# A change to a kernel

A Trainium2 kernel in Tile. Each change is traced through the code before it is run; then its result is given, and at the end why.

## The inputs

From the reference program:

~~~python
D_MODEL = 1024
BATCH = 1
SEQ = 256
DEPTH = 2
CTX_LEN = 256
GRID_W = 64
HEAD_DIM = 64
ROPE_BASE = 10000.0
EPS = 1e-6
CHUNK = 128
D_RET = D_MODEL // 2
D_MLSTM = D_MODEL // 2
H_RET = D_RET // HEAD_DIM
H_MLSTM = D_MLSTM // HEAD_DIM
CONV_W = 3
AB_IN = 4 * D_RET + 4 * D_MLSTM + 4 * H_MLSTM
AB_SPLITS = tuple(int(s) for s in np.cumsum([D_RET] * 4 + [D_MLSTM] * 4))
H_ATTN = D_MODEL // HEAD_DIM
H_KV = 4
GQA_G = H_ATTN // H_KV
WINDOW = 128
BLK = 128
ATTN_IN = D_MODEL + 2 * H_KV * HEAD_DIM
D_FF = ((8 * D_MODEL // 3 + 255) // 256) * 256
N_MIXERS = 2
N_LAYERS_A = (DEPTH + 1) // 2
N_LAYERS_B = DEPTH // 2
N_MOD = 6
MLA_HEADS = 16
Q_LORA = 512
KV_LORA = 256
QK_NOPE = 64
QK_ROPE = 32
V_HEAD = 64
ROPE_THETA = 10000.0
Q_BLOCK = 128
MASK_VALUE = -1e30
GDN_HEADS = 8
GDN_DK = 128
GDN_DV = 128
CONV_K = 4
CHUNK_2 = 64
D_FF_2 = 2816
N_EXPERTS = 8
TOP_K = 2
D_FF_EXPERT = 1408
MLA_IN = Q_LORA + KV_LORA + QK_ROPE
_drawn_inputs = setup_inputs
def setup_inputs(seed=0):
    out = dict(first_inputs(seed))
    for name, value in second_inputs(seed + 1).items():
        if name != "x":
            out[name + "_2"] = value
    return out
def setup_inputs(seed=0):
    import zlib
    import numpy as np
    out = dict(_drawn_inputs(seed))
    spreads = {}
    factors = {'norm_w': 3.653,
     'ret_norm_w': 6.27,
     'mlstm_conv_b': 8.0,
     'mlstm_norm_w': 8.0,
     'attn_q_norm_w': 8.0,
     'attn_k_norm_w': 8.0,
     'attn_sink': 8.0,
     'norm_mix_2': 2.932,
     'mla_q_norm_2': 7.936,
     'mla_kv_norm_2': 3.218,
     'gdn_out_norm_2': 10.787,
     'norm_ffn_2': 8.0}
    for name, (base, spread) in spreads.items():
        noise = np.random.default_rng([zlib.crc32(name.encode()), seed]).standard_normal(out[name].shape)
        drawn = base * np.exp(spread * noise) if base else spread * noise
        out[name] = __import__('jax').numpy.asarray(drawn.astype(out[name].dtype))
    for name, factor in factors.items():
        out[name] = (out[name] * factor).astype(out[name].dtype)
    return out
~~~

## The kernel

This version passes the check below. Parts that the changes do not touch are left out, as marked.

~~~python
import itertools
import math
from contextlib import ExitStack
import numpy as np
import concourse.bass as bass
import concourse.tile as tile
from concourse import mybir
F32 = mybir.dt.float32
FR = mybir.dt.float32r
I32 = mybir.dt.int32
U32 = mybir.dt.uint32
AF = mybir.ActivationFunctionType
# ... lines 13 to 15 left out
P = 128
D = 1024
KD = 8
SEQ = 256
EPS = 1e-6
RSQRT_MAGIC = 1597463007.0
RAW_BUFS = 8
LOOK = 3
WBUFS = 4
# ... lines 25 to 30 stand in the diff
PI32 = 3.1415925
def _cols(a):
    return np.asarray(a).reshape(-1, P).T
def _rep(a):
    a = np.asarray(a).reshape(1, -1)
    return np.broadcast_to(a, (P, a.shape[1]))
def _wblock(w, k0, kn, c0, cn):
    b = w[k0 * P:(k0 + kn) * P, c0:c0 + cn]
    return b.reshape(kn, P, cn).transpose(1, 0, 2).reshape(P, kn * cn)
def _gu(w, k0, kn, g0, u0, n):
    g = w[k0 * P:(k0 + kn) * P, g0:g0 + n].reshape(kn, P, n)
    u = w[k0 * P:(k0 + kn) * P, u0:u0 + n].reshape(kn, P, n)
# ... lines 43 to 48 stand in the diff
    while n < dff:
        s = min(256, dff - n)
        if s == 256:
            t += [_gu(w, 0, 4, n, dff + n, 256), _gu(w, 4, 4, n, dff + n, 256)]
        else:
# ... lines 54 to 60 left out
def _pack_ab_in(w):
# ... lines 62 to 64 left out
    g = np.zeros((D, P), w.dtype)
    for q, ty in enumerate((0, 2, 1, 3)):
        g[:, 32 * q:32 * q + 8] = w[:, 4096 + 8 * ty:4096 + 8 * ty + 8]
    return (feat(0) + feat(512) + feat(1536) + feat(3584) + tok(1024) + [_wblock(g, 0, 8, 0, P)]
            + feat(2048) + feat(2560) + tok(3072))
def host_packs(i):
# ... lines 71 to 78 stand in the diff
    w = f["ffn_w_in"][0]
    p["ffn0_in"] = [_gu(w, 0, 8, P * j, 2816 + P * j, P) for j in range(22)]
    w = f["ffn_w_out"][0]
    p["ffn0_out"] = [_wblock(w, 11 * fh + k0, kn, 512 * n, 512)
                     for fh in range(2) for n in range(2) for k0, kn in FF0_SPLITS]
    w = f["attn_w_in"][0]
    p["attn_in"] = [_wblock(w, 4 * kh, 4, 512 * n, 512) for n in (2, 0, 1) for kh in range(2)]
    w = f["attn_w_out"][0].reshape(2, 2, 4, 64, D).transpose(0, 2, 1, 3, 4).reshape(D, D)
# ... lines 87 to 92 left out
    w = f["mla_w_kvb_2"][0].reshape(256, 16, 2, 64).transpose(0, 2, 1, 3).reshape(256, 2048)
# ... lines 94 to 108 left out
def _ada_b(i):
    return np.concatenate([np.asarray(i["ada_b"]), np.asarray(i["ada_b_2"])], axis=0)
def host_vecs(i):
    f = {k: np.asarray(v) for k, v in i.items()}
    gb = np.zeros((P, 1), np.float32)
# ... lines 114 to 120 stand in the diff
        "gate_b": gb,
        "conv_w": _cols(f["mlstm_conv_w"]), "conv_b": _cols(f["mlstm_conv_b"]),
        "mix_w": np.concatenate([_cols(f["ret_norm_w"]), _cols(f["mlstm_norm_w"])], axis=1),
        "qn": _rep(f["attn_q_norm_w"]), "kn": _rep(f["attn_k_norm_w"]), "sink": _rep(f["attn_sink"]),
        "mla_qn": _cols(f["mla_q_norm_2"]), "mla_kvn": _cols(f["mla_kv_norm_2"]),
        "gconv_w": _cols(f["gdn_conv_w_2"]), "gdn_on": _cols(f["gdn_out_norm_2"]),
        "a_log": _rep(f["gdn_a_log_2"]), "dt_bias": _rep(f["gdn_dt_bias_2"]),
        "ada_b": _cols(_ada_b(i)),
        "router": f["moe_w_router_2"][0].reshape(8, P, 8).transpose(1, 0, 2).reshape(P, 64),
    }
def weight_order(where, part):
    n = lambda pack: range(len(where[pack]))
    down = lambda pack: [(pack, i, where[pack][i][1] // D) for i in n(pack)]
    up = lambda pack, k=4: [(pack, i, k) for i in n(pack)]
    if part == "m0":
        first = [("ab_in", i, 8, k0) for k0 in (0, 4) for i in AB_ORDER[:FIRST]]
# ... lines 137 to 152 left out
def both(*pieces):
    return [(pc, h) for pc in pieces for h in range(2)]
PARTS = ("m0", "f0", "m1", "f1", "m2", "f2", "m3", "f3")
AB_ORDER = (*range(4), 8, 9, *range(4, 8), *range(10, 17))
def host_consts():
    f = np.float32
    r = np.arange(P)
    sel = np.zeros((P, 2), f)
# ... lines 161 to 163 left out
    rows = np.repeat(np.arange(4, dtype=f), 64)
    colp = np.tile(np.arange(64, dtype=f), 4)
    inv = (f(10000.0) ** (-np.arange(16, dtype=f) / f(16))).astype(f)
    ang = np.concatenate([rows[:, None] * inv, colp[:, None] * inv], axis=1).astype(f)
    cos, sin = np.cos(ang).astype(f), np.sin(ang).astype(f)
    rot = np.zeros((P, P), f)
# ... lines 170 to 175 left out
    for m in (2, 4, 8, 16, 32, 64, 128):
        same = (r[:, None] // m) == (r[None, :] // m)
        masks.append((same & ((r[:, None] // (m // 2)) % 2 == 1) & ((r[None, :] // (m // 2)) % 2 == 0)).astype(f))
    ident = np.eye(P, dtype=f)
    lower = np.where(r[None, :] <= r[:, None], f(0), neg)
    return {
        "cc": {"ident": ident, "sel": sel},
        "c0": {"d": (np.arange(384)[None, :] - P - r[:, None]).astype(f),
               "cosT": np.tile(cos.T, (4, 1)), "sinT": np.tile(sin.T, (4, 1)), "rot": rot},
        "c1": {"cos_tok": cos.reshape(2, P, 32).transpose(1, 0, 2).reshape(P, 64),
               "sin_tok": sin.reshape(2, P, 32).transpose(1, 0, 2).reshape(P, 64),
               "win_mask": np.concatenate([lower, np.where(r[None, :] >= r[:, None], f(0), neg)], axis=1)},
        "c2": {"inv_freq": _rep(inv), "causal": lower},
        "c3": {"tri_incl": (r[:, None] <= r[None, :]).astype(f), "ones": np.ones((P, P), f),
               "lvl1T": masks[0].T},
        "c5": {"lvl": np.concatenate(masks[1:], axis=1)},
        "c4": {"tri_strict": (r[:, None] < r[None, :]).astype(f), "iota": _rep(r.astype(f)),
               "sel8": (r[:, None] % 32 == np.arange(8)[None, :]).astype(f)},
    }
def _offsets(arrs):
    o, n = [], 0
    for a in arrs:
        o.append((n, a.shape[1]))
        n += a.shape[1] * P
    return o, n
def host_arrays(inputs):
    packs = host_packs(inputs)
    arrays, where = {}, {}
    for name, tiles in packs.items():
        where[name], _ = _offsets(tiles)
        arrays["w_" + name] = np.concatenate([np.ascontiguousarray(t).reshape(-1) for t in tiles])
    cols = {}
    for group, d in (("vecs", host_vecs(inputs)), *host_consts().items()):
        at = 0
        for k, a in d.items():
            cols[k] = (group, at, a.shape[1])
# ... lines 212 to 218 stand in the diff
    arrays["fnorm"] = np.ascontiguousarray(_rep(inputs["final_norm_2"]))
    return arrays, where
class Route:
    E = 8
    def __init__(self, k, job, A, B):
# ... lines 224 to 228 left out
        router = k.col("router", 0, 8 * E).rearrange("p (k e) -> p k e", e=E)
        self.ar = k.t(k.const, [P, 8, 32], "cs0")
        nc.gpsimd.memset(self.ar, 0.0)
        nc.vector.tensor_tensor(out=self.ar[:, :, 0:E], in0=router, in1=A[:, :, 0:1].to_broadcast([P, 8, E]), op=ALU.mult)
        pb, self.br = k.ps()[:, :E], k.t(pool, [P, E], "br")
        for c in range(8):
            nc.tensor.matmul(pb, B[:, c, 0:1].to_broadcast([P, P]), router[:, c], start=c == 0, stop=c == 7)
        nc.scalar.copy(self.br, pb)
        self.logits = [None, None]
    def turn(self, b, sT):
# ... lines 239 to 242 left out
        pt = [k.ps().rearrange("p (c t) -> p c t", c=4) for _ in range(2)]
        for c in range(8):
            nc.tensor.transpose(pt[c // 4][:, c % 4], job.s[b][:, P * c:P * c + P], k.ident)
        other = nc.vector.tensor_copy if b else nc.scalar.copy
        other(sT[:, 4:8], pt[1])
        self.turned = nc.scalar.copy(sT[:, 0:4], pt[0])
        self.sT = sT
    def score(self, b):
        k, nc, sT = self.k, self.k.nc, self.sT
        other = nc.vector.tensor_copy if b else nc.scalar.copy
        pa, acc = k.ps()[:, :P], k.w512(P)
        for c in range(8):
            g = c % 4
            nc.tensor.matmul(pa[32 * g:32 * g + 32, :], self.ar[:, c], sT[:, c], start=c < 4, stop=c >= 4)
        done = other(acc, pa)
# ... lines 258 to 260 left out
        nc.tensor.matmul(self.logits[b], acc, k.col("sel8", 0, self.E), start=True, stop=True)
    def choose(self, b):
        k, E = self.k, self.E
        vec = k.nc.vector
        T = lambda n, w=E, bufs=1: k.t(self.pool, [P, w], n, bufs=bufs)
        lg, eq, ix = (T(n) for n in ("lg", "eq", "ix"))
        one1, one2 = (T(n, bufs=2) for n in ("one1", "one2"))
        m1, m2, i1, w1, w2 = (k.tiny(1) for _ in range(5))
        io = k.col("iota", 0, E)
# ... lines 270 to 289 left out
    def place(self, b):
        k, sel, pe = self.k, self.sel, self.k.nc.tensor
        pc = k.ps()[:, :self.E]
# ... lines 293 to 336 left out
class Norm:
# ... lines 338 to 343 left out
        self.hi, self.lo, self.f, self.room = [None] * n, [None] * n, {}, None
# ... lines 345 to 352 left out
    def step(self, b, i):
        k, nc, x = self.k, self.k.nc, self.xs[b]
        if i <= self.SQ1:
# ... lines 356 to 358 left out
            self.squared = nc.scalar.activation(k.w512(), x[:, 512 * h:512 * h + 512], AF.Square,
                                                accum_out=self.ss[b][:, h:h + 1])
# ... lines 361 to 381 left out
class Kern:
# ... lines 383 to 387 left out
        self.const = pool("const")
        self.wp = pool("wp")
        self.small = pool("small")
        self.gate = pool("gate")
# ... lines 392 to 406 left out
    def t(self, pool, shape, tag, dt=F32, bufs=1):
        return pool.tile(shape, dt, tag=tag, name=self.uid(tag), bufs=bufs)
    def w512(self, n=512, dt=F32):
        pool, bufs = self.tmp
        return self.t(pool, [P, 512], "w512", dt, bufs)[:, :n]
    def w1k(self, pool, bufs=2):
# ... lines 413 to 415 left out
    def ps(self):
        return self.t(self.psp, [P, 512], "ps", bufs=8)
# ... lines 418 to 422 left out
    def col(self, name, i=0, n=1):
        g, at, _ = self.where["cols"][name]
        return self.grp[g][:, at + i:at + i + n]
    def raw(self, pack, i, c0, c1):
        o, w = self.where[pack][i]
        if self.loan and self.at + len(self.ready) >= self.loan[0]:
            t = self.loan.pop()()
            if len(self.loan) == 1:
                self.loan = []
        else:
            t = self.t(self.wp, [P, 1024], "raw", bufs=RAW_BUFS)
        t = t[:, :c1 - c0]
        self.nc.sync.dma_start(t, self.d["w_" + pack][o:o + P * w].rearrange("(p w) -> p w", p=P)[:, c0:c1])
        return t
    def split(self, src, hi, lo):
        self.first = self.nc.scalar.copy(hi, src)
        self.nc.vector.tensor_tensor(out=lo, in0=src, in1=hi.bitcast(F32), op=ALU.subtract)
    def wk(self, pack, i, k, lo=0, hi=None):
        n = self.where[pack][i][1] // k
        step = max(1, 1024 // n)
        for k0 in range(lo, hi or k, step):
# ... lines 444 to 449 left out
    def ahead(self, n):
        while len(self.ready) < n and self.at + len(self.ready) < len(self.order):
# ... lines 452 to 457 left out
            hi = self.t(pool, [P, 1024], "whi", FR, bufs=bufs)[:, :w]
            lo = self.t(pool, [P, 1024], "wlo", FR, bufs=bufs)[:, :w]
# ... lines 460 to 528 left out
    def rms(self, x, dim, junk):
        ss = self.tiny(1)
        self.nc.scalar.activation(junk, x, AF.Square, accum_out=ss)
        self.nc.gpsimd.tensor_scalar(ss, ss, 1.0 / dim, EPS, ALU.mult, ALU.add)
        return self.rsqrt(ss, 1)
    def head_r(self, xs, H, dim, mult, eps):
        n = len(xs)
        v = self.tiny(n * H)
        for i, x in enumerate(xs):
            sq = self.w512(H * dim).rearrange("p (h e) -> p h e", h=H)
# ... lines 539 to 552 left out
            self.nc.scalar.activation(self.tiny(1), self.one, func)
    def setup(self):
        nc = self.nc
        for name in ("vecs", "cc"):
            self.group(name, self.const, nc.sync)
# ... lines 558 to 634 stand in the diff
                nc.scalar.copy(m[pc, v][:, 512 * h:512 * h + 512], pg)
            return
        pt = self.ps()[:, 0:8].rearrange("p (j v) -> p j v", v=2)
        for j in range(4):
# ... lines 639 to 647 stand in the diff
        return Norm(self, x, [b // 2 for b in range(blocks)], A, B)
    def parts(self):
        if not self.hl:
            self.hl = [self.t(self.hp, [P, 2, 8, P], n, FR) for n in ("hi", "lo")]
        return self.hl
    def norm_h(self, job):
        job.tiles = self.parts()
        for z, t in zip((job.hi, job.lo), job.tiles):
# ... lines 656 to 659 left out
    def xT(self, s, g, A, B, v, hi=None, lo=None):
        nc = self.nc
        pt = self.ps()
        for j in range(4):
            c = 4 * g + j
            nc.tensor.transpose(pt[:, P * j:P * j + P], s[:, P * c:P * c + P], self.ident)
        f = self.w512().rearrange("p (j t) -> p j t", j=4)
        for j in range(4):
            c = 4 * g + j
            a, bb = A[:, c, v:v + 1], B[:, c, v:v + 1]
            if j % 2:
                nc.scalar.activation(f[:, j], pt[:, P * j:P * j + P], AF.Identity, bias=bb, scale=a)
                if hi is not None:
                    self.split(f[:, j - 1:j + 1], hi[:, c - 1:c + 1], lo[:, c - 1:c + 1])
# ... lines 674 to 676 left out
    def resid(self, x, gate, h, psum, eng=None):
        s = slice(512 * h, 512 * h + 512)
        t = self.w512()
        self.nc.vector.tensor_tensor(out=t, in0=psum, in1=gate[:, s], op=ALU.mult)
        return (eng or self.nc.vector).tensor_tensor(out=x[:, s], in0=x[:, s], in1=t, op=ALU.add)
    def down_mm(self, a, KC, k, w, acc, b, hs=(0, 1)):
# ... lines 683 to 685 left out
    def lead(self, a, pack, begun, pool=None):
        if pool:
            self.tail = pool, pack, (8 - TAIL) * D
        ws = (w for i in range(len(self.where[pack])) for w in self.wk(pack, i, 2))
        begun += [[], ws, [[self.ps() for _ in range(2)]]]
        for k in range(8 - TAIL):
            look, self.look = self.look, LOOK if pool else 0
            begun[0].append(next(ws))
# ... lines 694 to 696 left out
    def down(self, a, KC, pack, gate, job, early, pool, first=None, begun=None):
        self.tail = pool, pack, (KC - TAIL) * D
        if KC == 8:
            lead, ws, acc = begun
        else:
            acc = [[self.ps() for _ in range(2)]]
            kn = [w // D for _, w in self.where[pack]]
            ws = (w for i, n in enumerate(kn) for w in self.wk(pack, i, n))
        acc.append([self.ps() for _ in range(2)])
# ... lines 706 to 739 left out
    def ffn(self, mods, pack, job, nxt):
        nc = self.nc
        with ExitStack() as es:
# ... lines 743 to 753 left out
            late = None
            self.table(AF.Silu, job.squared)
            for j in range(11):
# ... lines 757 to 763 left out
                late = lambda j=j, a=a: turn(j, a)
# ... lines 765 to 772 left out
        acc = [self.ps()[:, :n] for _ in blks]
# ... lines 774 to 839 left out
    def mixer0(self, mods):
# ... lines 841 to 843 left out
        with ExitStack() as es:
# ... lines 845 to 847 left out
            with ExitStack() as es2:
                hp = self.pool(es2, "l0h")
                hi = self.t(hp, [P, 8, 512], "h_hi", FR)
                lo = self.t(hp, [P, 8, 512], "h_lo", FR)
                xq = [self.t(keep, [P, 2, D], z) for z in ("q", "k")]
                xn = [xq[b // 2][:, b % 2] for b in range(4)]
                junk = mix[0].rearrange("p (u b) h e -> p u (b h e)", u=2)
# ... lines 855 to 871 left out
                def modulate(cs):
                    A, B = mods[1], mods[0]
# ... lines 874 to 893 left out
                with ExitStack() as es3:
                    rows = self.mlstm_rows(*gates, keep, self.pool(es3, "l0g"))
# ... lines 896 to 911 left out
    def feat(self, h, i, acc=None, lo=0, hi=8, side={}):
        acc = acc or [self.ps() for _ in range(2)]
# ... lines 914 to 920 left out
        for b, acc in enumerate(self.proj(h, "ab_in", base, 512, range(4))):
            self.nc.scalar.copy(dst[:, b, :, 0:64], acc.rearrange("p (h e) -> p h e", h=8))
    def retention(self, h, keep, hp, gt, mix, begun):
# ... lines 924 to 927 left out
        for name, base in (("q", 0), ("k", 2)):
            dst = self.t(keep, [P, 4, 512], name)
# ... lines 930 to 945 left out
        def head(hd):
            lgf, lgb = self.col("lg", hd), self.col("lg", 8 + hd)
            T = self.t(hp, [P, 2, 384], "rT", bufs=2)
# ... lines 949 to 966 left out
            for s in range(4):
                nt = 256 if s < 2 else 512
                pS = p01[:, 256 * s:256 * s + 256] if s < 2 else self.ps()
# ... lines 970 to 973 left out
                else:
                    tt = T[:, :, SL[s % 2]]
                    o, pS = (z.rearrange("p (a t) -> p a t", a=2) for z in (o, pS))
# ... lines 977 to 1000 left out
        pg = self.ps()
# ... lines 1002 to 1007 left out
    def mlstm_in(self, h, keep, turn):
        vec, act = self.nc.vector, self.nc.scalar
        qk = []
        for ci, name in enumerate(("q", "k")):
            dst = self.t(keep, [P, 4, 512], name)
# ... lines 1013 to 1073 left out
    def mlstm(self, q_, k_, mv, rows, mix, mp, side, half):
# ... lines 1075 to 1077 left out
        idr = self.t(mp, [64, 64], "idr", FR)
# ... lines 1079 to 1082 left out
        def weights(hd, dr):
            rw = 32 * dr + hd
# ... lines 1085 to 1104 left out
        def weigh(W, pieces, p01, pS):
            blk = {(b, b): P * b for b in range(4)}
# ... lines 1107 to 1116 left out
        def apply(hd, dr, W, blk):
            rw = 32 * dr + hd
# ... lines 1119 to 1127 left out
            dst = mix[:, :, hd]
# ... lines 1129 to 1134 left out
        def scores(hd, W):
# ... lines 1136 to 1138 left out
            pS = [p01[:, 0:256], p01[:, 256:512], self.ps(), self.ps()]
# ... lines 1140 to 1213 left out
    def attn1(self, mods, job):
        nc = self.nc
        vec, act, pe, gp = nc.vector, nc.scalar, nc.tensor, nc.gpsimd
        with ExitStack() as es:
# ... lines 1218 to 1234 left out
            def rope(x, out, name, b, H):
                C, S = tab[name]
                f = lambda z: z.rearrange("p h (a j) -> p h a j", a=2)
                bc = lambda z: z[:, b].unsqueeze(1).to_broadcast([P, H, 2, 32])
# ... lines 1239 to 1242 left out
            with ExitStack() as es2:
                hp = self.pool(es2, "ath")
# ... lines 1245 to 1249 left out
                for z, n in ((job.hi, "hi"), (job.lo, "lo")):
                    z[:] = [t for u in range(2) for t in
                            self.t(hp, [P, 2, 8, P], n, FR, bufs=2).rearrange("p b k t -> b p k t")]
                h = job.hi, job.lo
# ... lines 1254 to 1258 left out
                hp = self.pool(es2, "ath2")
                qT = self.t(pool, [P, 16, 256], "qT", FR)
                kT, kl = (self.t(pool, [P, 4, 512], n, FR) for n in ("kT", "kl"))
                def keys():
# ... lines 1263 to 1265 left out
                    for b in range(4):
                        act.copy(v[:, b], accs[b][:, 256:])
                    k3 = [z[:, :256].rearrange("p (h e) -> p h e", h=4) for z in accs]
                    r = [z for u in range(2) for z in self.head_r(k3[2 * u:2 * u + 2], 4, 64, 1.0 / 64, EPS)]
                    for b in range(4):
                        kn = self.w512(256).rearrange("p (h e) -> p h e", h=4)
                        vec.tensor_tensor(out=kn, in0=k3[b], in1=r[b].unsqueeze(2).to_broadcast([P, 4, 64]), op=ALU.mult)
                        kd.append(self.t(hp, [P, 4, 2, 64], "kd", bufs=4))
                        if b < 2:
                            rope(kn, kd[b][:, :, 0], "kn", b, 4)
                        else:
                            vec.tensor_tensor(out=kd[b][:, :, 0], in0=kn,
                                              in1=self.col("kn", 0, 64).unsqueeze(1).to_broadcast([P, 4, 64]), op=ALU.mult)
                        act.copy(kd[b][:, :, 1], kd[b][:, :, 0])
                    yield
                    for b in range(4):
                        pt = self.ps().rearrange("p (h t) -> p h t", h=4)
                        for kv in range(4):
                            pe.transpose(pt[:, kv], kd[b][:, kv].rearrange("p u e -> p (u e)"), self.ident)
                        self.split(pt, kT[:, :, P * b:P * b + P], kl[:, :, P * b:P * b + P])
                def queries(n):
# ... lines 1287 to 1290 left out
                    qs = [self.t(hp, [P, 8, 2, 64], "qn", FR, bufs=2) for _ in range(2)]
                    for b in range(2):
                        q = self.w512().rearrange("p (h e) -> p h e", h=8)
                        rope(q3[b], q, "qn", b, 8)
                        self.split(q, *(qs[b][:, :, i] for i in range(2)))
                    rq[n] = self.head_r(q3, 8, 64, 1.0 / 64, EPS)
                    yield
                    for b in range(2):
                        for g in range(2):
                            pt = self.ps().rearrange("p (c t) -> p c t", c=4)
                            for c in range(4):
                                pe.transpose(pt[:, c], qs[b][:, 4 * g + c].rearrange("p i e -> p (i e)").bitcast(F32),
                                             self.ident)
                            act.copy(qT[:, 8 * n + 4 * g:8 * n + 4 * g + 4, P * b:P * b + P], pt)
                self.pipe([keys(), queries(0), queries(1)], fill=1, newest=True)
            self.hp = self.pool(self.es, "hp", right=False)
# ... lines 1307 to 1314 stand in the diff
            def unit(b, pr, e, g2, PT, po):
                off = P * (1 - b)
                kv = 2 * pr + e
                mx, den, m2 = self.tiny(2), self.tiny(2), self.tiny(2)
                pS, px = [], []
                for i in range(2):
                    q = qT[:, 4 * kv + 2 * g2 + i, P * b:P * b + P]
# ... lines 1322 to 1328 stand in the diff
                vec.scalar_tensor_tensor(out=mx, in0=mx, scalar=-1.0, in1=r, op0=ALU.mult, op1=ALU.mult)
                snk = slice(4 * kv + 2 * g2, 4 * kv + 2 * g2 + 2)
                vec.tensor_tensor(out=mx, in0=mx, in1=nsink[:, snk], op=ALU.min)
                vec.tensor_tensor(out=m2, in0=mx, in1=nsink[:, snk], op=ALU.subtract)
                for i in range(2):
                    p = self.t(pool, [P, 512], "pexp", bufs=7)
                    act.activation(p, pS[i], AF.Exp, bias=mx[:, i:i + 1], scale=r[:, i:i + 1], accum_out=den[:, i:i + 1])
                    px.append(p)
# ... lines 1337 to 1343 left out
                for i in range(2):
                    pt = self.ps().rearrange("p (c t) -> p c t", c=4)
                    for c in range(4):
                        pe.transpose(pt[:, c], px[i][:, P * c:P * c + P], self.ident)
                    act.copy(PT[:, :, 2 * g2 + i], pt)
# ... lines 1349 to 1351 left out
                if e == 0:
                    po.append(self.ps())
# ... lines 1354 to 1356 left out
                if e:
                    c4 = slice(4 * pr, 4 * pr + 4)
                    self.split(po[0].rearrange("p (g t) -> p g t", g=4), oh[:, b, c4], ol[:, b, c4])
# ... lines 1360 to 1377 left out
            self.tmp = self.small, 4
            return job
    def mla(self, mods, job):
        nc = self.nc
        vec, act, pe, gp = nc.vector, nc.scalar, nc.tensor, nc.gpsimd
        H = 16
        scale = 96 ** -0.5
        with ExitStack() as es:
# ... lines 1386 to 1412 left out
            def rope(x, b, n, out):
                f = lambda z: z.rearrange("p h (a j) -> p h a j", a=2)
                bc = lambda z: z[:, b].unsqueeze(1).to_broadcast([P, n, 2, 16])
# ... lines 1416 to 1424 left out
            hp = self.pool(es3, "mlah")
            job.room = lambda b: self.t(hp, [P, H, 96], "cat0").rearrange("p h e -> p (h e)")[:, :D]
            h = job.hi, job.lo
            def latent(i0, dim, n, w, out):
# ... lines 1429 to 1441 left out
                for b in range(2):
                    pt = self.ps()
                    for c in range(kc):
                        pe.transpose(pt[:, P * c:P * c + P], ss[b][:, P * c:P * c + P], self.ident)
                    o = self.w512(dim).rearrange("p (c t) -> p c t", c=kc)
                    for c in range(kc):
                        if c % 2:
                            act.mul(o[:, c], pt[:, P * c:P * c + P], self.col(w, c))
                        else:
                            vec.tensor_scalar(o[:, c], pt[:, P * c:P * c + P], self.col(w, c), None, ALU.mult)
                    self.split(o, *(z[:, :, P * b:P * b + P] for z in out))
            kr = self.t(hp, [P, 2, 32], "kr")
            kvl, ql = ([self.t(hp, [P, kc, 256], f"l{kc}{i}", FR) for i in range(2)] for kc in (2, 4))
            cat = [self.t(hp, [P, H, 96], f"cat{b}") for b in range(2)]
            def cat_T(b, dst):
                for g in range(4):
                    pt = self.ps().rearrange("p (h t) -> p h t", h=4)
                    for i in range(4):
                        pe.transpose(pt[0:96, i], cat[b][:, 4 * g + i], self.ident)
                    act.copy(dst[:, 4 * g:4 * g + 4, P * b:P * b + P], pt[0:96])
                    yield
            self.pipe([latent(0, 256, 288, "mla_kvn", kvl), latent(2, 512, 512, "mla_qn", ql)], fill=1, newest=True)
            def kv_up(n):
                w = list(self.wk("mla_kvb", n, 2))
                for b in range(2):
                    for hf in range(2):
# ... lines 1468 to 1471 left out
                        if n == 0:
                            act.copy(cat[b][:, 8 * hf:8 * hf + 8, 0:64], acc.rearrange("p (h e) -> p h e", h=8))
                        else:
                            done = act.copy(v[:, b, 512 * hf:512 * hf + 512], acc)
                if n:
                    self.table(AF.Exp, done)
                if n == 0:
                    for b in range(2):
                        rk = self.t(hp, [P, 32], "rk", bufs=2)
                        rope(kr[:, b:b + 1], b, 1, rk.unsqueeze(1))
                        gp.tensor_copy(cat[b][:, :, 64:96], rk.unsqueeze(1).to_broadcast([P, H, 32]))
# ... lines 1483 to 1488 left out
            cat = [self.t(hp, [P, H, 96], f"cat{b}") for b in range(2)]
            for n in range(3):
                w = list(self.wk("mla_qb", n, 4))
                for b in range(2):
                    acc = self.ps()
                    for k in range(4):
                        self.mm3(acc, [z[:, k, P * b:P * b + P] for z in ql], w[k], k == 0, k == 3)
                    act.copy(cat[b].rearrange("p h e -> p (h e)")[:, 512 * n:512 * n + 512], acc)
            for b in range(2):
                rope(cat[b][:, :, 64:96], b, H, cat[b][:, :, 64:96])
            self.fill()
# ... lines 1500 to 1507 stand in the diff
                [room(2, f"l4{i}") for i in range(2)], [room(3, "cat0"), room(1, "l20")]))
            def unit(b, c):
                nk = P * (b + 1)
                pS = self.ps()[:, :2 * nk].rearrange("p (i k) -> p i k", i=2)
                mx, den = self.tiny(2), self.tiny(2)
# ... lines 1513 to 1519 stand in the diff
                for i in range(2):
                    act.activation(p[:, i], pS[:, i], AF.Exp, bias=mx[:, i:i + 1], scale=scale,
                                   accum_out=den[:, i:i + 1])
                vec.reciprocal(den, den)
                for i in range(2):
# ... lines 1525 to 1529 left out
                for i in range(2):
                    for kb in range(b + 1):
                        pe.transpose(pt[:, i, kb], p[:, i, P * kb:P * kb + P], self.ident)
                PT = pT[c % 4][:, :2 * nk].rearrange("p (i c t) -> p i c t", i=2, c=b + 1)
                act.copy(PT, pt)
# ... lines 1535 to 1541 left out
                self.split(po, oh[:, b, c], ol[:, b, c])
# ... lines 1543 to 1553 left out
            self.tmp = self.small, 4
            return job
    def gdn(self, mods, job):
        nc = self.nc
        vec, act, pe, gp = nc.vector, nc.scalar, nc.tensor, nc.gpsimd
        H = 8
        with ExitStack() as es:
            pool = self.pool(es, "gd")
            self.group("c3", pool)
            tri, ones = self.col("tri_incl", 0, P), self.col("ones", 0, P)
            sz = self.t(pool, [P, 2, D], "sz")
# ... lines 1565 to 1573 left out
            bc4 = lambda z: z.unsqueeze(2).to_broadcast([P, 4, P])
            bcm = lambda z: z.unsqueeze(1).to_broadcast([P, 4, P])
# ... lines 1576 to 1587 left out
            def decay(b, h0):
                pg = h4of(self.ps())
# ... lines 1590 to 1604 left out
            def level(lv, b, h0):
                mask = bcm(self.col("lvl", P * lv, P)).bitcast(I32)
# ... lines 1607 to 1643 left out
            with ExitStack() as es2:
                hp = self.pool(es2, "gdh")
# ... lines 1646 to 1648 left out
                ab = self.t(hp, [P, 2, 2, H], "ab")
# ... lines 1650 to 1659 left out
                bc = lambda z: z.unsqueeze(1).to_broadcast([P, 2, H])
# ... lines 1661 to 1668 left out
                pc = self.ps()[:, :32].rearrange("p (a b h) -> p a b h", a=2, b=2)
# ... lines 1670 to 1751 left out
            def second():
                halves = [(h0, slice(h0, h0 + 4)) for h0 in (0, 4)]
# ... lines 1754 to 1809 left out
    def experts(self, rnd, mods, route, pool):
        nc = self.nc
        vec, act, pe, gp = nc.vector, nc.scalar, nc.tensor, nc.gpsimd
        A, B, gate = mods[4], mods[3], mods[5, 0]
# ... lines 1814 to 1818 left out
        late = []
# ... lines 1820 to 1882 left out
        def expert(e):
# ... lines 1884 to 1920 left out
            def scatter():
# ... lines 1922 to 1927 left out
                for b in range(2):
                    for hf in range(2):
                        po = self.ps()
                        parts = [(i, y_) for i in (e - 1, e) for y_ in ys[i, hf]]
                        for n, (i, y_) in enumerate(parts):
                            pe.matmul(po, back[i % 2][0][:, P * b:P * b + P], y_, start=n == 0, stop=n == 3)
                        self.resid(self.x[:, b], gate, hf, po, None if e == 7 else gp)
# ... lines 1935 to 1939 left out
            if e % 2:
                late.append(scatter)
        got, ys = {}, {}
        self.filler.append(gather(0, steps))
        while 0 not in got:
            self.fill()
        for e in range(8):
            if e % 2 == 0 and e < 6:
                self.filler.append(gather(e // 2 + 1))
# ... lines 1949 to 1954 left out
    def final(self, y, fn):
# ... lines 1956 to 1964 left out
        def done(b, last):
# ... lines 1966 to 1970 left out
            for h, eng in enumerate((self.nc.sync, self.nc.scalar)):
# ... lines 1972 to 1974 left out
    def main(self, out):
        self.out = out
        self.setup()
        self.stream([o for p in PARTS for o in weight_order(self.where, p)])
        m, job = {}, None
        self.mod(0, [(pc, h) for h in range(2) for pc in (1, 0)], m, True)
        for l, mixer in enumerate((self.mixer0, self.attn1, self.mla, self.gdn)):
            job = mixer(m, job) if l else mixer(m)
# ... lines 1983 to 1992 stand in the diff
    from concourse.bass_utils import run_bass_kernel_spmd
    arrays, where = host_arrays(inputs)
    nc = bacc.Bacc("TRN2", target_bir_lowering=False, num_devices=1)
    dram = {n: nc.dram_tensor(f"in_{n}_dram", a.shape, mybir.dt.from_np(a.dtype), kind="ExternalInput").ap()
            for n, a in arrays.items()}
    out = nc.dram_tensor("out_0_dram", (SEQ, D), F32, kind="ExternalOutput").ap()
# ... lines 1999 to 2002 left out
    r = run_bass_kernel_spmd(nc, [{f"in_{n}_dram": a for n, a in arrays.items()}], core_ids=[0])
    return r.results[0]["out_0_dram"].reshape(1, SEQ, D)
~~~

## The check

Each version is built for the chip and then run in the instruction-level simulator with its race detector on. The run must end, and the outputs must be finite and agree with the reference within bounds. A version can fail by a data race, a semaphore race, a deadlock, NaN or inf, wrong values, a read of memory that it has not written, or a refusal by the build. The simulator fills memory that was never written with NaN and refuses most reads of bytes that still belong to an earlier tile. Tile gives a tile its slot at its first write; tiles of one tag take their slots in the order in which the code first writes them, while other ready work may be reordered; a deadlock over slots is found when the kernel is built. The race detector takes semaphore waits and drains, with what follows from them, as order. Queue order serves between TensorE's matmuls and transposes, except in the row-tile case below; on another engine it does not order a compute instruction's write after an earlier compute instruction's read, whatever the distance. It also counts as data races, when nothing orders them, two engines on one PSUM bank and 32-partition quadrant, reads included; two matmuls from different row tiles of one tiling mode into one bank and quadrant; and two Pool instructions in which different Q7 cores both read or both write the same 16 partitions, the cores being counted from each operand's start partition. A wait on an engine's compute instruction covers its earlier compute instructions. Most reads of SBUF or PSUM bytes last written under another tensor's name are refused, padding included.

## Change 1, to the kernel above

~~~diff
--- before.py
+++ after.py
@@ -25,6 +25,7 @@
 TAIL = 4
 FIRST = 3
 MW = 5
+ADA = 4
 MF = (0, 2, 4, 6, 8, 9)
 ROUND_MAGIC = 12582912.0
 TWO_PI = (6.28125, 0.0019350051879882812, 3.019916050561733e-07)
@@ -43,6 +44,8 @@
     return np.concatenate([g, u], axis=2).transpose(1, 0, 2).reshape(P, kn * 2 * n)
 def _pack_ada(w):
     return [_wblock(w, 4 * kh, 4, 512 * n, 512) for n in range(12) for kh in range(2)]
+def _pack_ada_T(w):
+    return list(w.T.reshape(-1, P, D))
 def _pack_ffn_in(w, dff):
     t = []
     n = 0
@@ -71,8 +74,8 @@
     f = {k: np.asarray(v) for k, v in i.items()}
     p = {}
     for l in range(2):
-        p[f"ada{l}"] = _pack_ada(f["ada_w"][l])
-        p[f"ada{l + 2}"] = _pack_ada(f["ada_w_2"][l])
+        p[f"ada{l}"] = (_pack_ada_T if l else _pack_ada)(f["ada_w"][l])
+        p[f"ada{l + 2}"] = _pack_ada_T(f["ada_w_2"][l])
     p["ab_in"] = _pack_ab_in(f["ab_w_in"][0])
     w = f["ab_w_out"][0]
     p["ab_out"] = [_wblock(w, 4 * kh, 4, 512 * n, 512) for n in range(2) for kh in range(2)]
@@ -114,7 +117,7 @@
     for q, ty in enumerate((0, 2, 1, 3)):
         gb[32 * q:32 * q + 8, 0] = f["mlstm_gate_b"][0][ty]
     return {
-        "c": _cols(f["c"]), "c_ctx": _cols(f["c_ctx"]), "c_2": _cols(f["c_2"]),
+        "c": _cols(f["c"]), "c_ctx": _cols(f["c_ctx"]),
         "nw": np.concatenate([_cols(f["norm_w"]), *[
             _cols(np.stack([f["norm_mix_2"][l], f["norm_ffn_2"][l]])) for l in range(2)]], axis=1),
         "lg": _rep(f["ret_log_gamma"]),
@@ -212,7 +215,8 @@
             at += a.shape[1]
         arrays[group] = np.ascontiguousarray(np.concatenate(list(d.values()), axis=1, dtype=np.float32))
     where["cols"] = cols
-    arrays["gate_b"] = np.ascontiguousarray(_ada_b(inputs).reshape(4, 6, 2, 512)[:, [2, 5]].reshape(16, 512))
+    arrays["gate_b"] = np.ascontiguousarray(np.asarray(inputs["ada_b"])[0].reshape(6, 2, 512)[[2, 5]].reshape(4, 512))
+    arrays["c_row"] = np.concatenate([np.asarray(inputs[n]).reshape(1, D) for n in ("c", "c_ctx", "c_2")])
     arrays["x"] = np.ascontiguousarray(np.asarray(inputs["x"])[0])
     arrays["ctx"] = np.ascontiguousarray(np.asarray(inputs["ctx"])[0])
     arrays["pos"] = np.ascontiguousarray(np.asarray(inputs["positions_2"]).reshape(2, P).T)
@@ -558,77 +562,122 @@
         self.ident = self.col("ident", 0, P)
         self.selr = self.t(self.const, [P, 2], "selr", FR)
         nc.vector.tensor_copy(self.selr, self.col("sel", 0, 2))
+        self.idr = self.t(self.const, [P, P], "idr", FR)
+        nc.vector.tensor_copy(self.idr, self.ident)
         self.mhalf = self.t(self.const, [P, 8], "mhalf")
         nc.gpsimd.memset(self.mhalf, -0.5)
         self.one, self.minus, self.e = (self.t(self.const, [P, 1], n) for n in ("one", "minus", "e"))
         for z, val in ((self.one, 1.0), (self.minus, -1.0), (self.e, math.e)):
             nc.gpsimd.memset(z, val)
-        self.cs = []
-        for blk, names in enumerate((("c", "c_ctx"), ("c_2",))):
-            cs = self.t(self.const, [P, 8, 32], f"cs{blk}")
-            nc.gpsimd.memset(cs, 0.0)
-            for v, name in enumerate(names):
-                nc.scalar.activation(cs[:, :, v], self.col(name, 0, 8), AF.Silu)
-            self.cs.append(cs)
+        self.cs = self.t(self.const, [P, 8, 32], "cs0")
+        nc.gpsimd.memset(self.cs, 0.0)
+        for v, name in enumerate(("c", "c_ctx")):
+            nc.scalar.activation(self.cs[:, :, v], self.col(name, 0, 8), AF.Silu)
     def load_x(self, name, pool, tag):
         t = self.t(pool, [P, 2, D], tag)
         for b in range(2):
             self.nc.gpsimd.dma_start(t[:, b], self.d[name][b * P:(b + 1) * P])
         return t
-    def mod(self, *a):
-        g = self.ada(*a)
+    def mod(self, l, pieces, m, *a):
+        g = (self.ada if l else self.ada0)(l, pieces, m, *a)
         self.adas.append(g)
         self.filler.append(g)
-    def ada(self, l, halves, m, eager=False):
+    def ada0(self, l, halves, m, eager=False):
         nc = self.nc
-        cs = self.cs[l // 2]
-        nv = 2 if l == 0 else 1
         late = None
         for pc, h in halves:
             gate = pc in (2, 5)
             if h == 0:
                 if gate:
-                    for v in range(nv):
+                    for v in range(2):
                         m[pc, v] = self.t(self.gate, [P, D], "g", bufs=4)
                 else:
                     m[pc] = self.t(self.small, [P, 8, 2], f"mod{pc}", bufs=2)
-            if True:
-                n = 2 * pc + h
-                if gate:
-                    ab = self.t(self.small, [2, 512], "ab")
-                    r = 4 * l + 2 * (pc // 5) + h
-                    nc.sync.dma_start(ab, self.d["gate_b"][r:r + 1].to_broadcast([2, 512]))
-                rw = [self.raw(f"ada{l}", 2 * n + k // 4, 512 * (k % 4), 512 * (k % 4) + 1024)
-                      .rearrange("p (k n) -> p k n", k=2) for k in range(0, 8, 2)]
+            n = 2 * pc + h
+            if gate:
+                ab = self.t(self.small, [2, 512], "ab")
+                r = 2 * (pc // 5) + h
+                nc.sync.dma_start(ab, self.d["gate_b"][r:r + 1].to_broadcast([2, 512]))
+            rw = [self.raw("ada0", 2 * n + k // 4, 512 * (k % 4), 512 * (k % 4) + 1024)
+                  .rearrange("p (k n) -> p k n", k=2) for k in range(0, 8, 2)]
+            yield True
+            pa = self.ps()
+            for k in range(8):
+                g = k % 4
+                self.moded = nc.tensor.matmul(pa[32 * g:32 * g + 32, :], self.cs[:, k, :], rw[k // 2][:, k % 2, :],
+                                              start=k < 4, stop=k >= 4)
+            if late:
+                late()
+            two = self.t(self.small, [P, 2, 512], "acc", FR)
+            if gate:
+                t = self.w512()
+                nc.scalar.copy(t, pa)
+                nc.vector.tensor_tensor(out=t[0:2], in0=t[0:2], in1=ab, op=ALU.add)
+                acc = two[:, 0], two[:, 1]
+                self.split(t, *acc)
+            else:
+                acc = two[:, 0].bitcast(F32)
+                nc.scalar.copy(acc, pa)
+            late = lambda acc=acc, h=h, pc=pc: self.ada_out(pc, h, acc, m)
+            if eager and h == 0:
+                late()
+                late = None
+            yield
+        yield
+        late()
+    def ada(self, l, pieces, m):
+        nc = self.nc
+        cs = [self.t(self.small, [P, 2, 512], "acc").rearrange("p a n -> p (a n)")]
+        if l == 1 and 0 in pieces:
+            cs.append(self.t(self.gate, [P, D], "g", bufs=4))
+            junk = self.t(self.gate, [P, D], "g", bufs=4)
+        for v, c in enumerate(cs):
+            r = 2 if l > 1 else v
+            nc.scalar.dma_start(c, self.d["c_row"][r:r + 1].to_broadcast([P, D]))
+            nc.scalar.activation(c, c, AF.Silu)
+        for pc in pieces:
+            gate = pc in (2, 5)
+            out = self.t(self.small, [P, 8, 2], f"mod{pc}", bufs=2)
+            for k0 in range(0, 8, ADA):
+                raw = [self.raw(f"ada{l}", 8 * pc + k, 0, D) for k in range(k0, k0 + ADA)]
                 yield True
-                pa = self.ps()
-                for k in range(8):
-                    g = k % 4
-                    self.moded = nc.tensor.matmul(pa[32 * g:32 * g + 32, :], cs[:, k, :], rw[k // 2][:, k % 2, :],
-                                     start=k < 4, stop=k >= 4)
-                if late:
-                    late()
-                if gate:
-                    t = self.w512()
-                    nc.scalar.copy(t, pa)
-                    nc.vector.tensor_tensor(out=t[0:2], in0=t[0:2], in1=ab, op=ALU.add)
-                    acc = [self.t(self.small, [P, 512], z, FR) for z in ("acc", "acl")]
-                    self.split(t, *acc)
-                else:
-                    acc = self.t(self.small, [P, 512], "acc")
-                    nc.scalar.copy(acc, pa)
-                late = lambda acc=acc, h=h, pc=pc: self.ada_out(l, pc, h, nv, acc, m)
-                if eager and h == 0:
-                    late()
-                    late = None
-                yield
-        if late:
+                for k, w in enumerate(raw, k0):
+                    for v, c in enumerate(cs):
+                        t = w if c is cs[-1] else junk
+                        nc.vector.scalar_tensor_tensor(out=t, in0=w, scalar=1.0, in1=c, op0=ALU.mult, op1=ALU.mult,
+                                                       accum_out=out[:, k, v:v + 1])
+                if k0 + ADA < 8:
+                    yield
+            col = out[:, :, 0:len(cs)]
+            bias = lambda n, i: self.col(n, i, 8).unsqueeze(2).to_broadcast([P, 8, len(cs)])
+            nc.gpsimd.tensor_tensor(out=col, in0=col, in1=bias("ada_b", 48 * l + 8 * pc), op=ALU.add)
+            if pc in (1, 4):
+                nc.gpsimd.tensor_scalar(col, col, 1.0, None, ALU.add)
+                nc.gpsimd.tensor_tensor(out=col, in0=col, in1=bias("nw", 8 * (2 * l + pc // 4)), op=ALU.mult)
+            if gate:
+                m[pc, 0] = self.rows(col)
+            else:
+                m[pc] = out
             yield
-            late()
-    def ada_out(self, l, pc, h, nv, acc, m):
+    def rows(self, col):
+        nc = self.nc
+        hi, lo = (self.t(self.small, [P, 8], z, FR) for z in ("ghi", "glo"))
+        col = col.rearrange("p k o -> p (k o)")
+        self.split(col, hi, lo)
+        g = self.t(self.gate, [P, D], "g", bufs=4)
+        for h in range(2):
+            pg = self.ps()
+            for j in range(4):
+                k = 4 * h + j
+                for z in (hi, lo):
+                    nc.tensor.matmul(pg[:, P * j:P * j + P], z[:, k:k + 1].to_broadcast([P, P]), self.idr,
+                                     start=j == 0 and z is hi, stop=j == 3 and z is lo)
+            nc.scalar.copy(g[:, 512 * h:512 * h + 512], pg)
+        return g
+    def ada_out(self, pc, h, acc, m):
         nc = self.nc
         if pc in (2, 5):
-            for v in range(nv):
+            for v in range(2):
                 pg = self.ps()
                 for i in range(2):
                     nc.tensor.matmul(pg, self.selr[:, v:v + 1].to_broadcast([P, P]), acc[i], start=i == 0, stop=i == 1)
@@ -639,9 +688,9 @@
             nc.tensor.matmul(pt[:, j, :], acc[:, P * j:P * j + P], self.col("sel", 0, 2), start=True, stop=True)
         dst = m[pc][:, 4 * h:4 * h + 4, :]
         bc = lambda name, i: self.col(name, i, 4).unsqueeze(2).to_broadcast([P, 4, 2])
-        nc.vector.tensor_tensor(out=dst, in0=pt, in1=bc("ada_b", 48 * l + 8 * pc + 4 * h), op=ALU.add)
+        nc.vector.tensor_tensor(out=dst, in0=pt, in1=bc("ada_b", 8 * pc + 4 * h), op=ALU.add)
         if pc in (1, 4):
-            nc.vector.scalar_tensor_tensor(out=dst, in0=dst, scalar=1.0, in1=bc("nw", 8 * (2 * l + pc // 4) + 4 * h),
+            nc.vector.scalar_tensor_tensor(out=dst, in0=dst, scalar=1.0, in1=bc("nw", 8 * (pc // 4) + 4 * h),
                                            op0=ALU.add, op1=ALU.mult)
     def norm(self, blocks, A, B):
         x = [self.x[:, 0], self.x[:, 1]] + ([self.cx[:, 0], self.cx[:, 1]] if blocks == 4 else [])
@@ -1307,8 +1356,7 @@
             es2 = ExitStack()
             pool = self.pool(es2, "ato")
             oh, ol = self.parts()
-            idr, mask = self.t(pool, [P, P], "idr", FR), self.t(pool, [P, 256], "mask", FR)
-            act.copy(idr, self.ident)
+            mask = self.t(pool, [P, 256], "mask", FR)
             act.copy(mask, self.col("win_mask", 0, 256))
             nsink = self.t(pool, [P, 16], "nsink")
             gp.tensor_scalar(nsink, self.col("sink", 0, 16), -1.0, None, ALU.mult)
@@ -1322,7 +1370,7 @@
                     z = self.ps()
                     pe.matmul(z, q, kT[:, kv], start=True, stop=False)
                     pe.matmul(z, q[0:64], kl[0:64, kv], start=False, stop=False)
-                    pe.matmul(z[:, off:off + P], idr, mask[:, P * b:P * b + P], start=False, stop=True)
+                    pe.matmul(z[:, off:off + P], self.idr, mask[:, P * b:P * b + P], start=False, stop=True)
                     vec.tensor_reduce(out=mx[:, i:i + 1], in_=z, axis=AX.X, op=ALU.max)
                     pS.append(z)
                 r = rq[pr][b][:, 4 * e + 2 * g2:4 * e + 2 * g2 + 2]
@@ -1500,8 +1548,7 @@
             for _ in cat_T(0, qT):
                 pass
             oh, ol = self.parts()
-            idr, mask = (self.t(hp, [P, P], n, FR) for n in ("idr", "mask"))
-            act.copy(idr, self.ident)
+            mask = self.t(hp, [P, P], "mask", FR)
             act.copy(mask, self.col("causal", 0, P))
             room = lambda n, tag: self.t(hp, [P, n, 512], tag)
             pexp, pT = ([t[:, i] for t in z for i in range(t.shape[1])] for z in (
@@ -1513,7 +1560,7 @@
                 for i in range(2):
                     hd = 2 * c + i
                     pe.matmul(pS[:, i], qT[:, hd, P * b:P * b + P], kT[:, hd, :nk], start=i == 0, stop=False)
-                    pe.matmul(pS[:, i, P * b:P * b + P], idr, mask, start=False, stop=i == 1)
+                    pe.matmul(pS[:, i, P * b:P * b + P], self.idr, mask, start=False, stop=i == 1)
                 vec.tensor_reduce(out=mx, in_=pS, axis=AX.X, op=ALU.max)
                 vec.tensor_scalar(mx, mx, -scale, None, ALU.mult)
                 p = pexp[c % 4][:, :2 * nk].rearrange("p (i k) -> p i k", i=2)
@@ -1983,10 +2030,10 @@
             self.fill_all()
             if l < 3:
                 nxt = {}
-                self.mod(l + 1, both(1, 0), nxt)
+                self.mod(l + 1, (1, 0), nxt)
                 job = self.ffn(m, f"ffn{l}", job, nxt) if l else self.ffn0(m, job, nxt)
                 m = nxt
-                self.mod(l + 1, both(2, 4, 3, 5), m)
+                self.mod(l + 1, (2, 4, 3, 5), m)
         self.moe(m, job)
 def kernel(**inputs):
     import concourse.bacc as bacc
~~~

### Trace

1. Hunks in order.
   - `ADA = 4`: raw tiles per step.
   - `_pack_ada_T`: 48 host tiles [128,1024] for ada1, ada2 and ada3.
   - Vecs lose `c_2`. `gate_b` shrinks to 4 rows and `c_row` [3,1024] is new in DRAM.
   - `setup`: const gains `idr` [128,128] FR, and `self.cs` becomes one tile.
   - `ada0`: the old matmul path for layer 0. Tag `acc` becomes [128,2,512] FR and `acl` goes.
   - `ada`: Vector dot products. Tags `acc`, `g`, `raw`, `mod{pc}`.
   - `rows`: tags `ghi`, `glo`, `g`, and two `ps` banks.
   - `ada_out` drops `l` and `nv`.
   - `attn1` and `mla` use `self.idr`.
   - `main` passes tuples of pieces.

2. Weight layout. `w.T` is [6144,1024], so tile 8·pc+k holds on partition p the weights of output feature 1024·pc+128·k+p. `raw(f"ada{l}", 8 * pc + k, 0, D)` has w=1024, so the last tile is 8·5+7=47 of 48. The sum over 1024 inputs goes to `out[:, k, v:v+1]`, the (p, k) layout that `xT` reads as `A[:, c, v:v+1]`. The bias column 48·l+8·pc+k is the same feature, because `_cols` cuts rows of 128; at l=3, pc=5, k=7 it is 191, the last of 192. The norm column 8·(2l+pc//4) is the old formula.

3. Which c? For l=1, row v gives c, then c_ctx; for l=2 and 3, row 2 gives c_2. That matches `("c", "c_ctx", "c_2")`. `ada_w_2[l]` goes to ada2 and ada3, which pairs with c_2.

4. Vector loop, l=1, pc=1, k=0. v=0: `c is cs[-1]` is false, so the product goes to `junk` and w survives. v=1: `t = w`, an in-place product after the last other use of w. With one c, `t = w` at once. At k=7 it is the same. Inputs, output and accumulator are SBUF from partition 0 in fp32, so no two inputs start in different quadrants. The accumulator is its own [P,1] output. That its fold is a plain sum is the evident use; the Trainium skill does not say it for this instruction.

5. Are columns read that nobody writes? `mod{pc}` has two columns, and for l≥2, or for pieces 2,4,3,5 of layer 1, only column 0 is written. `col = out[:, :, 0:len(cs)]` limits the bias steps to the written part. `norm` gives v = b//2, so 0 for two blocks. The four-block norm of layer 1 takes pieces 1 and 0, which have both columns by `if l == 1 and 0 in pieces`. `Route` takes `A[:, :, 0:1]` and `B[:, c, 0:1]`. No printed reader reaches the unwritten column.

6. Slots of `g`, four. Layer 0 fills m[2,0], m[2,1], m[5,0], m[5,1]. The generator for layer 1 is made after `self.fill_all()` behind mixer0, so its c_ctx row and `junk` want the two slots of m[2,·], whose residual belongs to the mixer; m[5,·] stay for ffn0. Later `g` tiles include m[2,0] and m[5,0] of layer 1, begun after ffn0. By then c_ctx and `junk` have had their last Vector access. At most four are live at once, so no cycle arises from the printed lines.

7. `acc`, one slot. In `ada0`, `late()` reads the earlier tile before the next `two` is first written, as the old single-buffered `acc` did. In `ada`, the c row is held for the whole generator. Could the second generator start before the first has finished? `(1, 0)` serves the norm at the end of the FFN and is queued ahead of `(2, 4, 3, 5)`. The fill body is left out, but a queue taken from the head closes this.

8. `raw`: four tiles per step as before (k in 0..8 by 2), eight per piece as before (two halves of four). So the eight slots and the loan count keep their balance. The yields per piece remain True, plain, True, plain.

9. `m[pc]` is now set at the end of a piece instead of the start. A consumer fetching the key early would raise an error. Any use of the values has to follow their writing in program order anyway, and `fill_all` precedes the later parts; the fetch sites inside the mixers are left out.

10. `rows`. Stationary `z[:, k:k+1].to_broadcast([P, P])` with identity moving gives out[m,n] = z[n,k]: column k becomes a row on all partitions. Bank bits: the first matmul (j=0, hi) clears the bank's bits and sets columns 0–127. j=0 lo adds. j=1 hi finds clear bits and overwrites, and its lo adds; the same holds up to j=3. The Trainium skill's PSUM page states exactly that: one clear per bank, then overwrite where the bit is clear. All are full-array matmuls, so there is one row tile.

11. `col.rearrange("p k o -> p (k o)")` merges k with step 2 and a unit o. The result is a plain strided [128,8] pattern. Whether the merge of a unit dim is accepted is not visible; the pattern itself is expressible. `len(cs)` is 1 for every gate, so o is always 1 there. `split` then writes `hi` on ScalarE and `lo` on VectorE, both [128,8].

12. Pool steps: `tensor_tensor` and `tensor_scalar` on SBUF only, all from partition 0, so each Q7 core keeps its own 16 partitions. Gate pieces get the bias and no +1, matching the old `ab` add.

13. `self.idr` is written by `nc.vector.tensor_copy(self.idr, self.ident)` in `setup`, like `selr`, before any reader. The printed uses in `attn1` and `mla` are both renamed. `mlstm` has its own [64,64] tile.

14. `Route` takes tag `cs0` again with the same [128,8,32]. `self.cs` has its last read in `ada0` of layer 0, so the slot is free. `gate_b` row 2·(pc//5)+h runs 0..3 over 4 rows.

15. Space: const −1024+512 bytes; small −2048 (`acl`) +2048 (`acc`) +256 (`mod2`, `mod5`) +64 (`ghi`, `glo`); vecs −32. The total shrinks.

16. Weighing: layout, slots, bank bits and written columns all close. The riskiest new access is the accumulated `out[:, k, v:v+1]` with its unwritten second column, closed by `col = out[:, :, 0:len(cs)]` and the v=0 readers. Doubts left are the unit-dim merge and key fetches in lines left out. The forecast is a pass.

Verdict before the run: it passes the check (chance of passing: 78 in 100).

### Result

The version passed the check.

## Why change 1 passed

A near version read memory that it had not written, or went out of bounds:

~~~text
RuntimeError: Attempt to read data for sbuf tensor mod1_685_3559 (id: 485) accessed memory that's uninitialized
~~~

From that version to this one:

~~~diff
--- before.py
+++ after.py
@@ -217,5 +217,5 @@
     where["cols"] = cols
     arrays["gate_b"] = np.ascontiguousarray(np.asarray(inputs["ada_b"])[0].reshape(6, 2, 512)[[2, 5]].reshape(4, 512))
-    arrays["c_row"] = np.concatenate([np.asarray(inputs[n]).reshape(1, D) for n in ("c", "c_2")])
+    arrays["c_row"] = np.concatenate([np.asarray(inputs[n]).reshape(1, D) for n in ("c", "c_ctx", "c_2")])
     arrays["x"] = np.ascontiguousarray(np.asarray(inputs["x"])[0])
     arrays["ctx"] = np.ascontiguousarray(np.asarray(inputs["ctx"])[0])
@@ -628,7 +628,12 @@
     def ada(self, l, pieces, m):
         nc = self.nc
-        c = self.t(self.small, [P, 2, 512], "acc").rearrange("p a n -> p (a n)")
-        nc.scalar.dma_start(c, self.d["c_row"][l // 2:l // 2 + 1].to_broadcast([P, D]))
-        nc.scalar.activation(c, c, AF.Silu)
+        cs = [self.t(self.small, [P, 2, 512], "acc").rearrange("p a n -> p (a n)")]
+        if l == 1 and 0 in pieces:
+            cs.append(self.t(self.gate, [P, D], "g", bufs=4))
+            junk = self.t(self.gate, [P, D], "g", bufs=4)
+        for v, c in enumerate(cs):
+            r = 2 if l > 1 else v
+            nc.scalar.dma_start(c, self.d["c_row"][r:r + 1].to_broadcast([P, D]))
+            nc.scalar.activation(c, c, AF.Silu)
         for pc in pieces:
             gate = pc in (2, 5)
@@ -638,10 +643,12 @@
                 yield True
                 for k, w in enumerate(raw, k0):
-                    nc.vector.scalar_tensor_tensor(out=w, in0=w, scalar=1.0, in1=c, op0=ALU.mult, op1=ALU.mult,
-                                                   accum_out=out[:, k, 0:1])
+                    for v, c in enumerate(cs):
+                        t = w if c is cs[-1] else junk
+                        nc.vector.scalar_tensor_tensor(out=t, in0=w, scalar=1.0, in1=c, op0=ALU.mult, op1=ALU.mult,
+                                                       accum_out=out[:, k, v:v + 1])
                 if k0 + ADA < 8:
                     yield
-            col = out[:, :, 0:1]
-            bias = lambda n, i: self.col(n, i, 8).unsqueeze(2)
+            col = out[:, :, 0:len(cs)]
+            bias = lambda n, i: self.col(n, i, 8).unsqueeze(2).to_broadcast([P, 8, len(cs)])
             nc.gpsimd.tensor_tensor(out=col, in0=col, in1=bias("ada_b", 48 * l + 8 * pc), op=ALU.add)
             if pc in (1, 4):
~~~

The place most likely to break was the second column of the layer 1 modulation tiles. The norm that ends ffn0 has to cover four blocks, since `attn1` loops over `for b in range(4)` (the `norm` call itself is in lines left out), and `[b // 2 for b in range(blocks)]` gives v=1 for the two context blocks, so `xT` reads `A[:, c, v:v+1]` and `B[:, c, v:v+1]` in column 1 of `mod1` and `mod0`. Tile's `out` is [128,8,2], and only what the code writes exists.

This version appends a second row when `if l == 1 and 0 in pieces`, loads `c_ctx` into it, and runs `for v, c in enumerate(cs)` with `accum_out=out[:, k, v:v + 1]`; `col = out[:, :, 0:len(cs)]` then carries the bias, the +1 and the norm weight over both columns. For pieces 2, 4, 3, 5 and layers 2 and 3, one column suffices, since v is 0 there.

The near version wrote only `accum_out=out[:, k, 0:1]` and had no `c_ctx` row. Its message names a `mod1` tile read while uninitialized. `ada0` writes both columns and the near `ada` writes column 0 for every k, so only column 1 can be unwritten; the repair fills it for layer 1 alone and passes, so the tile is the layer 1 scale. The deciding rule, no read of bytes never written, comes from the check and the message; which column is read comes from the code.

The trace in hindsight. The forecast was right. Step 5 decided it: it asked who writes column 1 and tied the four-block norm of layer 1 to the `if l == 1 and 0 in pieces` line, just the fault of the near version. Step 4 left the accumulator's fold to "evident use", and step 11 left the unit-dim merge open; the pass settles both for the builder and simulator. Steps 6, 7 and 9 leaned on left-out lines (residual order, the body of `fill`, where consumers fetch `m[pc]`); the pass shows no deadlock and no early fetch. The values on a chip are not run.

To carry over. When a rewrite computes a multi-column tile one column at a time, list every reader's column index, per layer and per piece, and match each to a write before dropping a column.
